# A change to a kernel

A Trainium2 kernel in Tile. Each change is traced through the code before it is run; then its result is given, and at the end why.

## The inputs

From the reference program:

~~~python
D_MODEL = 1024
BATCH = 1
SEQ = 1024
DEPTH = 2
DEC_BATCH = 1
DEC_SEQ = 32
PAST_LEN = 512
CHUNK = 64
Q_BLOCK = 128
MLA_HEADS = 4
MLA_NOPE = 64
MLA_ROPE = 32
MLA_V = 64
MLA_Q_LORA = 384
MLA_KV_LORA = 256
ROPE_THETA = 10000.0
GDN_HEADS = 4
GDN_DK = 128
GDN_DV = 128
CONV_W = 4
FOX_HEADS = 4
FOX_HD = 64
FOX_BIAS_INIT = 3.0
N_MEM = 256
MEM_HEADS = 4
MEM_HD = 128
D_FF = 4 * D_MODEL
ALPHA = (2 * DEPTH) ** 0.25
BETA = (8 * DEPTH) ** -0.25
LN_EPS = 1e-5
RMS_EPS = 1e-6
GDN_QK = GDN_HEADS * GDN_DK
GDN_V = GDN_HEADS * GDN_DV
GDN_CONV_DIM = 2 * GDN_QK + GDN_V
FOX_W = FOX_HEADS * FOX_HD
MLA_W = MLA_HEADS * MLA_V
MIX_WIDTH = MLA_W + GDN_V + FOX_W
MEM_W = MEM_HEADS * MEM_HD
IN_SPLITS = (MLA_Q_LORA, MLA_KV_LORA + MLA_ROPE, GDN_QK, GDN_QK, GDN_V, GDN_V, GDN_HEADS, GDN_HEADS,
             FOX_W, FOX_W, FOX_W, FOX_HEADS)
IN_DIM = sum(IN_SPLITS)
kernel_name = 'hybrid_streaming_encoder_step'
~~~

The reference program's inputs, by name, type and shape:

~~~text
x_prompt: float32 [1, 1024, 1024]
x_sample: float32 [1, 32, 1024]
cache_mla_ckv: float32 [2, 1, 512, 256]
cache_mla_kpe: float32 [2, 1, 512, 32]
cache_fox_k: float32 [2, 1, 512, 4, 64]
cache_fox_v: float32 [2, 1, 512, 4, 64]
cache_fox_logf: float32 [2, 1, 512, 4]
state_gdn: float32 [2, 1, 4, 128, 128]
state_gdn_conv: float32 [2, 1, 3, 1536]
cache_mem_k: float32 [2, 1, 256, 4, 128]
cache_mem_v: float32 [2, 1, 256, 4, 128]
mem_prompt: float32 [1, 256, 1024]
ln_in_g: float32 [1024]
ln_in_b: float32 [1024]
w_in: float32 [2, 1024, 3500]
qa_g: float32 [2, 384]
kva_g: float32 [2, 256]
w_uq: float32 [2, 384, 384]
w_ukv: float32 [2, 256, 512]
gdn_conv_w: float32 [2, 4, 1536]
gdn_a_log: float32 [2, 4]
gdn_dt_bias: float32 [2, 4]
gdn_norm_g: float32 [2, 128]
fox_bf: float32 [2, 4]
w_out: float32 [2, 1024, 1024]
w_xq: float32 [2, 1024, 512]
w_mk: float32 [2, 1024, 512]
w_mv: float32 [2, 1024, 512]
w_xo: float32 [2, 512, 1024]
w_ff1: float32 [2, 1024, 4096]
w_ff2: float32 [2, 4096, 1024]
ln_g: float32 [2, 3, 1024]
ln_b: float32 [2, 3, 1024]
~~~

## The kernel

This version passes the check below. Parts that the changes do not touch are left out, as marked.

~~~python
import math
from contextlib import ExitStack
import numpy as np
import concourse.bass as bass
import concourse.tile as tile
from concourse import mybir
F32 = mybir.dt.float32
F32R = mybir.dt.float32r
BF16 = mybir.dt.bfloat16
AF = mybir.ActivationFunctionType
ALU = mybir.AluOpType
AX = mybir.AxisListType
D = 1024
SEQ = 1024
NS = 32
T = SEQ + NS
PAST = 512
DEPTH = 2
NCH = 3
CW = T // NCH
CHUNKS = [(i * CW, CW) for i in range(NCH)]
HT, QT = T // 2, T // 4
EARLY = 4
ROW = 1062
H = 4
NT = SEQ // 128
ALPHA = (2 * DEPTH) ** 0.25
NEG = -1e30
P_LNG, P_LNB, P_QAG, P_KVG, P_CW, P_GNG, P_AL, P_B12, P_LAYER = 0, 24, 48, 51, 53, 101, 102, 106, 118
P_ING, P_INB, P_N = 2 * P_LAYER, 2 * P_LAYER + 8, 2 * P_LAYER + 16
C_ID, C_U, C_MG, C_EY1, C_FXS, C_HB, C_N = 0, 128, 256, 384, 416, 448, 450
def weave(a, b, n):
    for _ in a:
        for _ in range(n):
            next(b, None)
    for _ in b:
        pass
class Net:
    def __init__(self, ctx, tc, I, O):
        self.tc, self.nc, self.I, self.O = tc, tc.nc, I, O
        self.sb = ctx.enter_context(tc.tile_pool(name="sb", bufs=1))
        self.pp = ctx.enter_context(tc.tile_pool(name="pp", bufs=1, space=bass.MemoryType.PSUM))
        self.dp = ctx.enter_context(tc.tile_pool(name="dp", bufs=1, space=bass.MemoryType.DRAM))
        self.n = 0
        self.last_pv = []
        self.nsc = self.ncp = self.nps = 0
        self.todo = None
    BUFS = dict(u=6, r=6, k=1, x=4, q=3, gq=1, m=4, ln=2, S=3, sv=1, sqk=2, ws=2)
    PSUM = dict(w=3, s=2, t=1, o=2)
    def nm(self, s):
        self.n += 1
        return f"{s}_{self.n}"
    def tl(self, tag, shape, dt=F32, name="t", bufs=None):
        return self.sb.tile(list(shape), dt, tag=tag, bufs=bufs or self.BUFS[tag], name=self.nm(name))
    def col(self, name, n, bufs=1):
        return self.sb.tile([128, n], F32, tag="c_" + name, bufs=bufs, name=self.nm(name))
    def ps(self, tag):
        return self.pp.tile([128, 512], F32, tag=tag, bufs=self.PSUM[tag], name=self.nm("ps" + tag))
    def const(self, shape, dt, name):
        return self.sb.tile(shape, dt, tag=name, bufs=1, name=name)
    def dram(self, name, shape, dt=F32):
        return self.dp.tile(shape, dt, name=self.nm(name), tag=name, bufs=2)
    def split(self, hi, lo, src, eng=None):
        self.nc.scalar.copy(hi, src)
        (eng or self.nc.vector).tensor_sub(lo, src, hi.bitcast(F32))
    def mm3(self, ps, lhs, rhs, first, last):
        mm = self.nc.tensor.matmul
        mm(ps, lhs[0], rhs[0], start=first, stop=False)
        mm(ps, lhs[0], rhs[1], start=False, stop=False)
        return mm(ps, lhs[1], rhs[0], start=False, stop=last)
    def unit(self, src, cols=1024, tags="ww"):
        lo, hi = (self.tl(t, [128, 1024], F32R, name="wu", bufs=8 if t == "w" else None) for t in tags)
        for c in range(0, cols, 512):
            raw = self.tl("ws", [128, 512], name="ws")
            self.nc.sync.dma_start(raw, src[:, c:c + 512])
            self.split(hi[:, c:c + 512], lo[:, c:c + 512], raw)
        return hi, lo
    def k3(self, u, nk):
        return [a.rearrange("p (k m) -> p k m", k=nk) for a in u]
    def rsqrt(self, out, x, eps, scale=1.0):
        self.nc.scalar.activation(out, x, AF.Ln, bias=eps, scale=scale)
        self.nc.scalar.activation(out, out, AF.Exp, scale=-0.5)
    def par(self, l, off, i=0):
        c = l * P_LAYER + off + i
        return self.prm[:, c:c + 1]
    def consts(self):
        nc, I = self.nc, self.I
# ... lines 88 to 112 left out
        nc.vector.memset(self.eps6, 1e-6)
    def layer_norm(self, Y, g, b, X, c, dst, pe="", n=4, last=False):
        nc = self.nc
        c0 = c * CW
        cs = slice(c0, c0 + CW)
        y = lambda k: Y[k // 4][:, k % 4, cs]
        total = lambda ps, x, k=0, n=1: nc.tensor.matmul(ps[:, :CW], self.o1024, x, start=k == 0, stop=k == n - 1)
        pm = self.ps("o")
        if "s" in pe:
            for k in range(8):
                total(pm, y(k), k, 8)
        else:
            s = self.tl("ln", [128, CW], name="lns")
            nc.vector.tensor_add(s, y(0), y(1))
            for k in range(2, 8):
                nc.vector.tensor_add(s, s, y(k))
            total(pm, s)
        pv = self.ps("o")
        a = None
        some = [(k // 4, slice(k % 4, k % 4 + n)) for k in range(0, 8, n)]
        wide = lambda x: x[:, None, :].to_broadcast([128, n, CW])
        for j, (i, kn) in enumerate(some):
            nc.vector.tensor_sub(Y[i][:, kn, cs], Y[i][:, kn, cs], wide(pm[:, :CW]))
            for k in range(n * j, n * j + n):
                q = self.tl("q" if a else "ln", [128, CW], name="lnq")
                nc.scalar.activation(q, y(k), AF.Square)
                if "q" in pe:
                    total(pv, q, k, 8)
                elif k:
                    nc.vector.tensor_add(a, a, q)
                a = a or q
        if "q" not in pe:
            total(pv, a)
        rs = self.tl("q", [128, CW], name="lnr")
        self.rsqrt(rs, pv[:, :CW], self.eps5)
        for j, (i, kn) in enumerate(some):
            Yk = Y[i][:, kn, cs]
            nc.vector.tensor_mul(Yk, Yk, wide(rs))
            for k in range(n * j, n * j + n):
                if X is None and c == NCH - 1 and k % 2:
                    nc.vector.tensor_scalar(y(k), y(k), g[:, k:k + 1], b[:, k:k + 1], ALU.mult, ALU.add)
                else:
                    nc.scalar.activation(y(k), y(k), AF.Identity, bias=b[:, k:k + 1], scale=g[:, k:k + 1])
            if X is not None:
                hi, lo = (x[i][:, kn, cs] for x in X)
                self.split(hi, lo, Yk)
        if dst is not None:
            for i in range(2):
                (nc.sync if last else nc.gpsimd).dma_start(dst[:, 4 * i:4 * i + 4, cs], Y[i][:, :, cs])
    def new_x(self):
        return [[self.tl("u", [128, 4, ROW], F32R, name="X") for _ in range(2)] for _ in range(2)]
    def new_y(self, src, fill=True):
        Y = [self.tl("u", [128, 4, ROW], name="Y") for _ in range(2)]
        if fill:
            for c in range(NCH):
                self.fill_y(Y, src, c)
        return Y
    def fill_y(self, Y, src, c):
        cs = slice(c * CW, (c + 1) * CW)
        for i in range(2):
            self.nc.sync.dma_start(Y[i][:, :, cs], src[:, 4 * i:4 * i + 4, cs])
    def proj(self, W, rhs, nk, evict, chunks=range(NCH), order=None):
        for c in chunks:
            ps = self.ps("w")
            order = order or range(nk)
            for k in order:
                self.mm3(ps[:, :CW], [a[:, k, :] for a in W], rhs(k, c), k == order[0], k == order[-1])
            evict(c, ps[:, :CW])
    def xr(self, X):
        return lambda k, c: [x[k // 4][:, k % 4, c * CW:(c + 1) * CW] for x in X]
    def silu(self, y, n):
        nc = self.nc
        t = self.tl("x", [128, ROW], name="sg")[:, :n]
        nc.scalar.activation(t, y, AF.Exp, scale=-1.0)
        nc.scalar.activation(t, t, AF.Ln, bias=1.0)
        nc.scalar.activation(t, t, AF.Exp, scale=-1.0)
        nc.vector.tensor_mul(y, y, t)
    def gates(self, l, misc):
        nc = self.nc
        S = lambda name, n=36: self.col(name, n)
        pt = self.ps("t")
        for t in range(NT + 1):
            n = 128 if t < NT else NS
            nc.tensor.transpose(pt[:n, 32 * t:32 * t + 32], misc[64:96, 128 * t:128 * t + n], self.ident[64:96, 64:96])
        tmp = self.tl("r", [128, 7, 108], name="gt")
        x, ab, e, u, ru, lu, mn = (tmp[:, i, 0:108] for i in range(7))
# ... lines 199 to 237 left out
        G = S("G")
# ... lines 239 to 241 left out
        GL = S("GL")
        nc.vector.tensor_copy(GL, pg[:, 36:72])
        eG, eGL, dk = S("eG"), S("eGL"), S("dk")
        nc.scalar.activation(eG, G, AF.Exp)
        nc.scalar.activation(eGL, GL, AF.Exp)
        nc.vector.tensor_sub(dk, GL, G)
        nc.scalar.activation(dk, dk, AF.Exp)
        pr = self.ps("t")
        nc.tensor.transpose(pr[:36, :128], G, self.ident)
        gr = self.tl("m", [128, 128], name="gr")
        nc.scalar.copy(gr[:36], pr[:36, :128])
        gd = self.dram("gd", [36, 128])
        nc.scalar.dma_start(gd, gr[:36])
        return dict(G=v3(G), eG=v3(eG), eGL=v3(eGL), dk=v3(dk), beta=b3, gd=gd, logf=f3)
    def gdn_proj(self, l, h, X, more=(), park=False):
        nc, I, O = self.nc, self.I, self.O
        if park:
            far = self.dram("qkvz", [4, 128, ROW])
            row = lambda j: self.tl("x", [128, ROW], name="yp")
        else:
            out = self.tl("u", [128, 4, ROW], name="qkvz")
            row = lambda j: out[:, j]
        xps = []
        def conv(j):
            ct = 4 * j + h
            xp = xps[j]
            nc.gpsimd.dma_start(O["conv"][l, 0, ct], xp[:, 1024:1027])
            nc.gpsimd.dma_start(O["conv"][l, 1, ct], xp[:, 1059:1062])
            y = row(j)[:, :1059]
            cw = lambda i: self.par(l, P_CW, 4 * ct + i)
            nc.scalar.activation(y, xp[:, 0:1059], AF.Copy, scale=cw(0))
            for i in range(1, 4):
                nc.vector.scalar_tensor_tensor(y, xp[:, i:i + 1059], cw(i), y, ALU.mult, ALU.add)
            self.silu(y, 1059)
            if park:
                nc.gpsimd.dma_start(far[j, :, :1059], y)
        def evict(j):
            def fn(c, ps):
                xp = xps[j]
                c0 = c * CW
                n = min(CW, SEQ - c0)
                nc.scalar.copy(xp[:, 3 + c0:3 + c0 + n], ps[:, :n])
                if c == 0:
                    nc.vector.memset(xp[:, 0:3], 0.0)
                    nc.scalar.dma_start(xp[:, 1027:1030], I["conv_past"][l, 4 * j + h])
                if n < CW:
                    nc.scalar.copy(xp[:, 1030:1062], ps[:, n:])
            return fn
        if more:
            jobs = list(more)
            for j in range(3):
                xps.append(self.tl("xr"[j % 2], [128, ROW], name="xp"))
                jobs.append((self.k3(self.unit(I["w_in"][l, 4 * h + j]), 8), evict(j)))
            for c in range(NCH):
                for W, ev in jobs:
                    self.proj(W, self.xr(X), 8, ev, [c])
            for j in range(3):
                conv(j)
        else:
            for j in range(3):
                xps.append(self.tl("x", [128, ROW], name="xp"))
                self.proj(self.k3(self.unit(I["w_in"][l, 4 * h + j]), 8), self.xr(X), 8, evict(j))
                if j:
                    conv(j - 1)
        W = self.k3(self.unit(I["w_in"][l, 4 * h + 3]), 8)
        z = row(3)
        self.proj(W, self.xr(X), 8, lambda c, ps: nc.scalar.copy(z[:, c * CW:(c + 1) * CW], ps))
        if not more:
            conv(2)
        self.silu(z[:, :T], T)
        if not park:
            return out
        nc.gpsimd.dma_start(far[3, :, :T], z[:, :T])
# ... lines 315 to 320 left out
    def gdn_norms(self, ssk, beta):
        nc = self.nc
        n = ssk.shape[-1]
        rk, irk, nb2 = (self.col(a, 8, bufs=2)[:, :n] for a in ("drk", "dirk", "dnb2"))
        self.rsqrt(rk, ssk, self.eps6)
        nc.vector.scalar_tensor_tensor(irk, ssk, 1e-6, rk, ALU.add, ALU.mult)
        nc.vector.tensor_mul(nb2, rk, rk)
        nc.vector.scalar_tensor_tensor(nb2, nb2, -1.0, beta, ALU.mult, ALU.mult)
        return irk, nb2
    def gdn_rq(self, q):
        nc = self.nc
        sq = self.tl("r", [128, ROW], name="sq")
        nc.scalar.activation(sq[:, :SEQ], q[:, :SEQ], AF.Square)
        ps = self.ps("s")
        for t in range(NT):
            g, a = t % 4, t // 4
            nc.tensor.matmul(ps[32 * g:32 * g + 32, 128 * a:128 * a + 128], self.ones[:, 0:32], sq[:, 128 * t:128 * t + 128],
                             start=True, stop=True, tile_position=(0, 32 * g))
        for a in range(2):
            m = self.tl("m", [128, 128], name="ssq")
            nc.scalar.copy(m, ps[:, 128 * a:128 * a + 128])
            nc.tensor.transpose(ps[:, 256 + 128 * a:384 + 128 * a], m, self.ident)
        rq = self.col("drq", 8, bufs=2)
        self.rsqrt(rq, ps[:, 256:512].rearrange("p (t n) -> p t n", n=32)[:, :, 0], self.eps6)
        nc.vector.tensor_scalar_mul(rq, rq, 128.0 ** -0.5)
        return rq
    def substitute(self, L, W, pr):
        nc = self.nc
        for j in range(15):
            m = 15 - j
            nc.vector.tensor_mul(pr[:, :, :m], L[:, j:j + 1, j + 1:].to_broadcast([128, 8, m]),
                                 W[:, :, j:j + 1].to_broadcast([128, 8, m]))
            nc.vector.tensor_add(W[:, :, j + 1:], W[:, :, j + 1:], pr[:, :, :m])
# ... lines 354 to 357 left out
        ps = lambda: self.ps("s")[:p, :32 * nt].rearrange("p (t n) -> p t n", t=nt)
# ... lines 359 to 362 left out
        py = ps()
# ... lines 364 to 384 left out
    def gdn_inverse(self, Nt, beta):
# ... lines 386 to 388 left out
        W, pr, L = v(inv[:, 0:128], 8), v(inv[:, 128:256], 8), v(inv[:, 256:512], 16)
        R, TTw, T64 = v(inv[:, 0:256]), v(inv[:, 256:512]), v(inv[:, 512:1024])
        T, Z = T64[:, :, 0:32], T64[:, :, 32:64]
        TT, D, B = Nt, T, pr
# ... lines 393 to 419 left out
        py = self.level(Z, T, TTw, R, 4, NT)
# ... lines 421 to 433 left out
        for t in range(NT):
            Q = T64[:, t, 0:32]
# ... lines 436 to 451 left out
    def token_major(self, out, src, cols, n, scale):
        nc = self.nc
        for t in range(0, len(cols), 4):
            m = min(4, len(cols) - t)
            pt = self.ps("t")
            for i in range(m):
                c = cols[t + i]
                nc.tensor.transpose(pt[:n, 128 * i:128 * i + 128], src[:, c:c + n], self.ident)
            for i in range(m):
                nc.scalar.activation(out[:n, t + i], pt[:n, 128 * i:128 * i + 128], AF.Copy, scale=scale[:n, t + i:t + i + 1])
        return out
    def gdn_step(self, S, kT, qT, TT, Pt, kd, vs, eG, eGL, nb2, o, n, first=False):
        nc = self.nc
        m = lambda: self.tl("m", [128, 128], name="m")
# ... lines 466 to 510 left out
    def gdn_head(self, l, h, gt, y):
# ... lines 512 to 524 left out
        S = None
        for t in range(NT):
            cs = slice(128 * t, 128 * t + 128)
            S = self.gdn_step(S, k[:, cs], q[:, cs], TT[:, t], Pt[:, t], kd[:, t], vs[:, t],
# ... lines 529 to 532 left out
        nc, I, O = self.nc, self.I, self.O
        n = NS
        sq = self.tl("r", [128, H, 2, NS], name="ssq")
# ... lines 536 to 548 left out
        Gb, Nt, TT, W = (w[:, j] for j in range(4))
# ... lines 550 to 563 left out
        at = lambda a: a[:n, None, :].to_broadcast([n, H, 32])
# ... lines 565 to 575 left out
        nc, I, O = self.nc, self.I, self.O
# ... lines 577 to 632 left out
    def attend(self, heads, V, scale, tl, c0):
# ... lines 634 to 649 left out
        for h, pieces in enumerate(heads):
            P = self.tl("r", [128, ROW], name="P")
# ... lines 652 to 664 left out
    def later(self, fn):
        todo, self.todo = self.todo, fn
        if todo:
            todo()
    def attend_out(self, Ps, kts, r, V, tl, c0):
        nc, tc = self.nc, self.tc
        po = self.ps("o")
        with tc.issue_after(self.last_pv[-2]) if len(self.last_pv) > 1 else ExitStack():
            for k0 in range(0, kts, 2):
                ks = range(k0, min(k0 + 2, kts))
                pt = self.ps("s")
                PT = self.tl("x", [128, 2, 2, 128], name="PT")
# ... lines 677 to 693 left out
    def mask(self, ps, m):
        self.nc.tensor.matmul(ps, self.idb, m, start=False, stop=True)
    def attend_sample(self, kk, q, kn, K, Vn, Vp, mask, scale, tl0):
        nc = self.nc
# ... lines 698 to 703 left out
        P = self.tl("k", [128, ROW], name="sP")
# ... lines 705 to 719 left out
        PT = self.wt([128, 5, 128], "sPT")
        def transposed():
            pt = self.ps("s")
            p2 = self.ps("s")
            for t in range(4):
                nc.tensor.transpose(pt[:, 128 * t:128 * t + 128], P[:, 512 + 128 * t:640 + 128 * t], self.ident)
            nc.tensor.transpose(p2[:n, 0:128], P[:, 0:n], self.ident)
            nc.scalar.copy(PT[:, 0:4], pt)
            nc.vector.tensor_copy(PT[:n, 4], p2[:n, 0:128])
        def out():
            po = self.ps("o").rearrange("p (a n) -> p a n", a=2)
            for h in range(H):
                o = po[64 * (h % 2):64 * (h % 2) + 64, h // 2, 0:n]
                cs = slice(32 * h, 32 * h + 32)
                pos = (0, 64 * (h % 2))
                for i in range(4):
                    nc.tensor.matmul(o, Vp(i, h), PT[:, i, cs], start=i == 0, stop=False, tile_position=pos)
                nc.tensor.matmul(o, Vn[:n, h], PT[:n, 4, cs], start=False, stop=True, tile_position=pos)
            raw = self.tl("q", [128, 2, n], name="mxs")
            nc.scalar.copy(raw, po[:, :, 0:n])
            nc.scalar.dma_start(self.mix[tl0:tl0 + 2, :, SEQ:T].rearrange("a p n -> p a n"), raw)
# ... lines 741 to 744 left out
        nc.scalar.activation(a, raw[:, 0], AF.Square)
        for i in range(1, n):
            q = self.tl("q", [128, CW], name="rmq")
            nc.scalar.activation(q, raw[:, i], AF.Square)
            nc.vector.tensor_add(a, a, q)
        pv = self.ps("w")
        nc.tensor.matmul(pv[:, :CW], self.o1024, a, start=True, stop=True)
        rs = self.tl("q", [128, CW], name="rmr")
        self.rsqrt(rs, pv[:, :CW], self.eps6, scale=D / (128.0 * n))
        for i in range(n):
            nc.vector.scalar_tensor_tensor(raw[:, i], raw[:, i], g[:, i:i + 1], rs, ALU.mult, ALU.mult)
    def wt(self, shape, name, dt=F32):
        return self.tl("w", shape, dt, name=name, bufs=8)
    def raw_unit(self, src, cols=1024):
        t = self.tl("w", [128, 1024], name="wr", bufs=8)
        self.nc.sync.dma_start(t[:, :cols], src)
        return t
    def mla_lora(self, l, X):
        I, L0 = self.I, l * P_LAYER
        self.mqd = self.dram("mqd", [H, 96, 2, T])
        self.mkd = self.dram("mkd", [2, 128, 2, SEQ])
        self.mvd = self.dram("mvd", [T, 256])
        self.mqs = self.tl("sqk", [128, H, NS], name="qs")
        self.mks = self.tl("sqk", [128, H, NS], name="ks")
        todo = ()
        for i0, n, g, up in ((20, 3, P_QAG, self.up_q), (23, 2, P_KVG, self.up_kv)):
            if n == 3:
                U = [self.raw_unit(I["w_uq"][l, hp], 768) for hp in range(2)]
            else:
                U = self.raw_unit(I["w_ukv"][l])
            W = [self.k3(self.unit(I["w_in"][l, i0 + i]), 8) for i in range(n)]
            for c in range(NCH):
                raw = self.tl("x", [128, 3, CW], name="lora")
                for i in range(n):
                    self.proj(W[i], self.xr(X), 8, lambda c, ps: self.nc.scalar.copy(raw[:, i], ps), [c])
                    if i == 0 and todo:
                        todo[0]()
                if todo:
                    todo[1]()
                todo = (lambda raw=raw, n=n, g=g: self.rms_chunk(raw, n, self.prm[:, L0 + g:L0 + g + n]),
                        lambda raw=raw, U=U, c=c, up=up: up(l, U, raw, c))
        for f in todo:
            f()
    def up_q(self, l, U, raw, c):
# ... lines 789 to 792 left out
        for h in range(H):
            W = U[h // 2][:, 384 * (h % 2):384 * (h % 2) + 384].rearrange("p (k m) -> p k m", k=3)
# ... lines 795 to 797 left out
            b = self.tl("x", [128, 2, CW], F32R, name="qf")
            hi, lo = b[:, 0], b[:, 1]
            u, f = hi.bitcast(F32), lo.bitcast(F32)
            nc.scalar.copy(f[0:64], ps[0:64, :CW])
            nc.vector.tensor_mul(f[64:96], ps[64:96, :CW], tab[64:96])
            nc.vector.tensor_mul(u[64:96], ps[96:128, :CW], tab[96:128])
            nc.vector.tensor_add(f[64:96], f[64:96], u[64:96])
            if c == NCH - 1:
                nc.vector.tensor_copy(self.mqs[0:96, h], f[0:96, CW - NS:])
            self.split(hi[0:96], lo[0:96], f[0:96])
            nc.gpsimd.dma_start(self.mqd[h, :, :, cs], b[0:96].bitcast(F32))
    def up_kv(self, l, U, raw, c):
# ... lines 810 to 833 left out
    def mla_past(self, l):
        nc, I = self.nc, self.I
        self.mkp = self.dram("mkp", [2, 128, PAST])
        self.mvp = self.dram("mvp", [PAST, 256])
        U = self.raw_unit(I["w_ukv"][l])
# ... lines 839 to 849 left out
        for t in range(4):
# ... lines 851 to 856 left out
            yield
    def kpe(self, l, misc):
        nc, I, O = self.nc, self.I, self.O
        tab = self.tl("r", [128, ROW], name="tab")
# ... lines 861 to 876 left out
    def park_v(self, dst, ps, n=128):
        f = self.tl("q", [128, 256], name="vb")
        self.nc.scalar.copy(f[:n], ps[:n, :256])
        self.nc.gpsimd.dma_start(dst, f[:n])
        return f
    def load_v(self, src):
        V = [self.wt([128, 4, 256], "V") for _ in range(2)]
        for i, v in enumerate(V):
            self.nc.sync.dma_start(v, src[512 * i:512 * i + 512].rearrange("(t p) d -> p t d", p=128))
        return V
    def sample_v(self, src, name):
        v = self.tl("sv", [128, H, 64], name=name)
        self.nc.sync.dma_start(v[:NS].rearrange("p h d -> p (h d)"), src)
        return v
    def mla_head(self, h):
        A = self.tl("u", [128, 4, ROW], F32R, name="mlaA")
        hr = slice(64 * (h % 2), 64 * (h % 2) + 64)
        self.nc.sync.dma_start(A[0:96, 0:2, :T].bitcast(F32), self.mqd[h])
        self.nc.sync.dma_start(A[0:64, 2:4, :SEQ].bitcast(F32), self.mkd[h // 2, hr])
        self.nc.sync.dma_start(A[64:96, 2:4, :T].bitcast(F32), self.kped)
        return A
    def mla_sample(self, l):
        nc, I = self.nc, self.I
        K = [self.wt([128, 2, 512], "mlaK") for _ in range(2)]
        for hp in range(2):
            nc.sync.dma_start(K[hp][0:64], self.mkp[hp].rearrange("(a p) n -> p a n", a=2))
            for hh in range(2):
                nc.sync.dma_start(K[hp][64:96, hh], I["kpe_past"][l])
        Vp = self.wt([128, 4, H, 64], "mlaVp")
        nc.sync.dma_start(Vp.rearrange("p t h d -> p t (h d)"), self.mvp.rearrange("(t p) d -> p t d", p=128))
        Vn = self.sample_v(self.mvd[SEQ:T], "mlaVn")
        return lambda: self.attend_sample(96, self.mqs, self.mks, lambda h: K[h // 2][0:96, h % 2], Vn, lambda i, h: Vp[:, i, h],
                                          None, 96.0 ** -0.5, 0)
    def mla_attend(self, hp, A, V, b):
        def scores(a, q0, lo, hi):
            w = max(hi - lo, 256)
            def fn(ps):
                diag = hi == q0 + 128
                self.mm3(ps, [a[0:96, i, q0:q0 + 128] for i in range(2)],
                         [a[0:96, 2 + i, lo:lo + w] for i in range(2)], True, not diag)
                if diag:
                    self.mask(ps[:, hi - lo - 128:hi - lo], self.mmla)
            return hi - lo, w, fn
        self.attend_pair(scores, A, V, 96.0 ** -0.5, hp, hp, b)
    def attend_pair(self, scores, A, V, scale, hp, tl, b):
        ke = 128 * b + 128
        cut = (0, ke) if ke <= 512 else (0, ke // 2, ke)
        heads = [[scores(a, 128 * b, lo, hi) for lo, hi in zip(cut, cut[1:])] for a in A[2 * hp:2 * hp + 2]]
        self.attend(heads, [V[t // 4][:, t % 4, 128 * hp:128 * hp + 128] for t in range(NT)], scale, tl, 128 * b)
    def fox_proj(self, l, X):
        nc, I, O = self.nc, self.I, self.O
# ... lines 928 to 930 left out
        for i in range(4):
            W = self.k3(self.unit(I["w_in"][l, 16 + i]), 8)
# ... lines 933 to 960 left out
    def fox_cum(self, l, gt):
        nc, I = self.nc, self.I
# ... lines 963 to 978 left out
        F = self.col("F", 52)
# ... lines 980 to 1010 left out
    def fox_sample(self, l):
        nc, I, f = self.nc, self.I, self.frd
        ld = nc.sync.dma_start
        K = [self.wt([128, 2, 512], "foxK") for _ in range(2)]
# ... lines 1015 to 1032 left out
    def fox_attend(self, hp, A, V, b):
        nc = self.nc
        def scores(a, q0, lo, hi):
            w = max(hi - lo, 256)
            def fn(ps):
                diag = hi == q0 + 128
                qc = slice(q0, q0 + 128)
                nc.tensor.matmul(ps, a[:, 0, qc], a[:, 2, lo:lo + w], start=True, stop=False)
                nc.tensor.matmul(ps, a[0:68, 1, qc], a[0:68, 3, lo:lo + w], start=False, stop=not diag)
                if diag:
                    self.mask(ps[:, hi - lo - 128:hi - lo], self.mfox)
            return hi - lo, w, fn
        self.attend_pair(scores, A, V, 64.0 ** -0.5, hp, 6 + hp, b)
    def add_proj(self, Y, units, nk, rhs, ms, chunks=range(NCH), first=True, order=None):
        nc = self.nc
        for m in ms:
            def evict(c, ps):
                y = Y[m // 4][:, m % 4, c * CW:(c + 1) * CW]
                if first:
                    nc.vector.scalar_tensor_tensor(y, y, ALPHA, ps, ALU.mult, ALU.add)
                else:
                    nc.vector.tensor_add(y, ps, y)
            self.proj(units[m], rhs, nk, evict, chunks, order)
    def pair_units(self, src):
        U = []
        for u in range(4):
            a = [x.rearrange("p (m k n) -> p m k n", m=2, k=4) for x in self.unit(src[u])]
            U += [[x[:, i] for x in a] for i in range(2)]
        return U
    def mem_load(self):
        M = [self.tl("r", [128, 4, 256], name="ms") for _ in range(2)]
        for i in range(2):
            self.nc.sync.dma_start(M[i], self.I["memT"][:, 4 * i:4 * i + 4])
        return M
    def mem_kv(self, l, M):
        nc, I, O = self.nc, self.I, self.O
        self.kvd[l] = self.dp.tile([128, H, 768], F32, name=f"kvd_{l}", tag=f"kvd_{l}", bufs=1)
        mt = lambda k: M[k // 4][:, k % 4]
        for h in range(H):
            W = self.raw_unit(I["w_mk"][l, h]).rearrange("p (k m) -> p k m", k=8)
            ps = self.ps("w")
            for k in range(8):
                nc.tensor.matmul(ps[:, :256], W[:, k], mt(k), start=k == 0, stop=k == 7)
            f = self.tl("q", [128, 256], name="mk")
            nc.scalar.copy(f, ps[:, :256])
            nc.gpsimd.dma_start(O["mem_k"][l, h], f)
            b = self.tl("x", [128, 2, 256], F32R, name="mkv")
            self.split(b[:, 0], b[:, 1], f)
            nc.gpsimd.dma_start(self.kvd[l][:, h, 0:512], b.rearrange("p i n -> p (i n)").bitcast(F32))
            yield
        for i in range(2):
            W = [self.raw_unit(I["w_mv"][l, i, j]).rearrange("p (k m) -> p k m", k=4) for j in range(2)]
            ps = self.ps("w").rearrange("p (t n) -> p t n", t=2)
            for t in range(2):
                for k in range(8):
                    nc.tensor.matmul(ps[:, t], mt(k)[:, 128 * t:128 * t + 128], W[k // 4][:, k % 4], start=k == 0, stop=k == 7)
            f = self.tl("q", [128, 2, 256], name="mv")
            nc.scalar.copy(f, ps)
            nc.gpsimd.dma_start(O["mem_v"][l, :, 256 * i:256 * i + 256].rearrange("(t p) n -> p t n", p=128), f)
            for t in range(2):
                nc.gpsimd.dma_start(self.kvd[l][:, 2 * i:2 * i + 2, 512 + 128 * t:640 + 128 * t],
                                    f[:, t].rearrange("p (h n) -> p h n", h=2))
            yield
    def mem_scores(self, q, KV, c):
        nc = self.nc
        scale = 128.0 ** -0.5
        P = self.tl("q", [128, 2, 256], name="mP")
        st = self.col("msm", 4, 4)
        mx, sm = st[:, 0:2], st[:, 2:4]
        ps = self.ps("w").rearrange("p (b n) -> p b n", b=2)
        for b in range(2):
            self.mm3(ps[:, b], [x[:, c + 128 * b:c + 128 * b + 128] for x in q], (KV[:, 0], KV[:, 1]), True, True)
        nc.vector.tensor_reduce(mx, ps, axis=AX.X, op=ALU.max)
# ... lines 1106 to 1112 left out
    def mem_out(self, P, KV, out):
# ... lines 1114 to 1118 left out
        PT = self.tl("x", [128, 512], name="mPT")
# ... lines 1120 to 1126 left out
    def mem_sample(self, l, qs, out):
        nc, I = self.nc, self.I
        n = NS
        scale = 128.0 ** -0.5
        KV = self.tl("u", [128, H, 2, 256], name="KVs")
        nc.sync.dma_start(KV, I["mem_past"][l])
        ps = self.ps("w")
        for h in range(H):
            nc.tensor.matmul(ps[n * h:n * h + n, :256], qs[:, h], KV[:, h, 0], start=True, stop=True, tile_position=(0, n * h))
        P = self.tl("q", [128, 256], name="msP")
# ... lines 1137 to 1146 left out
        PT = self.tl("q", [128, 256], name="msPT")
# ... lines 1148 to 1158 left out
    def operand(self, his, los):
        rows = []
        for kinds in (his, los):
            row = []
            for kind in kinds:
                n = 4 // len(his) if kind in "rxk" else 1
                t = self.sb.tile([128, n, HT], F32R, tag=dict(g="gq", s="samp").get(kind, kind),
# ... lines 1166 to 1174 left out
        at = lambda k, c: [r[k][0][:, r[k][1], c * QT:(c + 1) * QT] for r in rows]
        return parts, at
    def large(self):
        t = self.tl("u", [128, 2, 4, HT], F32R, name="X")
        return [(k, 2, t[:, 0, k:k + 2], t[:, 1, k:k + 2]) for k in (0, 2)], lambda k, c: [t[:, s, k, c * QT:(c + 1) * QT] for s in range(2)]
    def split_block(self, parts, B):
        for k, n, hi, lo in parts:
            self.split(hi, lo, B[:, k:k + n])
    def blocks(self, Y):
        return [[Y[i][:, :, n * HT:(n + 1) * HT] for n in range(2)] for i in range(2)]
    def first_blocks(self, Y):
        X = []
        for i, kinds in enumerate((("rr", "rr"), ("rr", "xx"))):
            parts, at = self.operand(*kinds)
            self.split_block(parts, self.blocks(Y)[i][0])
            X.append(at)
        return X
# ... lines 1192 to 1195 left out
        def sub(out, a, b, eng=self.nc.vector):
            for h in halves:
                eng.tensor_sub(out[:, h], a[:, h], b[:, h])
# ... lines 1199 to 1210 left out
    def mix_weights(self, src, first=False):
# ... lines 1212 to 1216 left out
        def split(x):
            t = self.wt([128, 2, 512], "wu", F32R)
            self.split(t[:, 0], t[:, 1], x)
            return t.rearrange("p s (k m) -> p s k m", k=4)
        W = [None, None] if first else [split(A11), split(A12)]
# ... lines 1222 to 1227 left out
    def block_product(self, w, x):
        ps = {}
        for c in range(2):
            ps[c] = self.ps("wsowsowt"[self.nps % 8])[:, :QT]
            self.nps += 1
            for k in range(4):
                self.mm3(ps[c], w(k), x(k, c), k == 0, k == 3)
        return ps
    def ffn_first(self, l, X):
# ... lines 1237 to 1239 left out
        for j in range(EARLY):
            W = self.k3(self.unit(self.I["w_ff1"][l, 2 * j]), 8)
# ... lines 1242 to 1253 left out
    def ffn_up(self, l, X, W):
        nc, I = self.nc, self.I
        for j in range(16):
            if j:
                W = self.mix_weights(I["w_ff1"][l, 2 * j:2 * j + 2], j < EARLY)
            def product(i):
                ps.update(self.block_product(lambda k: [W[i][:, s, k] for s in range(2)], X[i]))
            def plus(out, x):
                for c in range(2):
                    nc.vector.tensor_add(out[:, c], ps[c], x[:, c])
            def square(i, n, x, c=0):
                nc.scalar.activation(x, x, AF.Relu)
                nc.scalar.activation(x, x, AF.Square)
                m = x.shape[1] * QT
                nc.gpsimd.dma_start(self.hid[2 * j + i, :, n * HT + c * QT:n * HT + c * QT + m], x.rearrange("p c n -> p (c n)"))
            new = lambda: self.tl("q", [128, 2, QT], name="ff")
# ... lines 1270 to 1302 left out
    def ffn_down(self, l, Y, norm):
        nc, I = self.nc, self.I
        for g in range(8):
            hid = []
            for j in range(4):
                if g % 2:
                    lo, hi = (self.tl(t, [128, ROW], F32R, name="hid")[:, :T] for t in ("rr", "rr", "rx", "xx")[j])
                else:
                    if j % 2 == 0:
                        two = self.tl("u", [128, 4, ROW], F32R, name="hid")
                    lo, hi = (two[:, 2 * (j % 2) + i, :T] for i in range(2))
                nc.sync.dma_start(lo.bitcast(F32), self.hid[4 * g + j])
                self.split(hi, lo, lo.bitcast(F32))
                hid.append((hi, lo))
            rhs = lambda k, c: [x[:, c * CW:(c + 1) * CW] for x in hid[k]]
            if g < 7:
                for u in range(4):
                    a = [x.rearrange("p (m k n) -> p m k n", m=2, k=4) for x in self.unit(I["w_ff2"][l, g, u])]
                    self.add_proj(Y, {2 * u + i: [x[:, i] for x in a] for i in range(2)}, 4, rhs, (2 * u, 2 * u + 1), first=g == 0)
            else:
                U = self.pair_units(I["w_ff2"][l, g])
                for c in range(NCH):
                    self.add_proj(Y, U, 4, rhs, range(8), [c], first=False)
                    norm(c)
    def layer(self, l, X, xd, last):
        nc, I, O = self.nc, self.I, self.O
        L0 = l * P_LAYER
        self.mix = self.dram("mix", [8, 128, T])
        self.samp = self.tl("samp", [128, H, 4, NS], name="samp", bufs=1)
        M = self.mem_load()
        W = self.k3(self.unit(I["w_misc"][l]), 8)
        misc = self.tl("x", [128, ROW], name="misc")
        y = self.gdn_proj(l, 0, X, [(W, lambda c, ps: nc.scalar.copy(misc[:, c * CW:(c + 1) * CW], ps))])
        for _ in self.mem_kv(l, M):
            pass
        gt = self.gates(l, misc)
        self.kpe(l, misc)
        self.fox_cum(l, gt)
        self.gdn_head(l, 0, gt, y)
        y = self.gdn_proj(l, 1, X)
        self.gdn_head(l, 1, gt, y)
        for h in (2, 3):
            y = self.gdn_proj(l, h, X, park=True)
            self.gdn_head(l, h, gt, y)
        TT, Gb = self.gdn_sample(l, gt)
# ... lines 1348 to 1350 left out
        A = [self.mla_head(h) for h in range(H)]
        ms = self.mla_sample(l)
        step = self.gdn_sample_step(l, gt, TT, Gb)
        for hp in range(2):
            rest = ()
            for b in range(NT):
                self.mla_attend(hp, A, Vm, b)
                if hp == 1 and b == 1:
                    rest = ms()
                elif rest:
                    rest[0]()
                    rest = rest[1:]
                if hp and b > 1:
                    next(step, None)
        for _ in step:
            pass
        Vf = self.load_v(self.fvd)
        A = [self.fox_head(h) for h in range(H)]
        fs = self.fox_sample(l)
        rest = ()
        for hp in range(2):
            for b in range(NT):
                self.fox_attend(hp, A, Vf, b)
                if hp == 0 and b == 3:
                    rest = fs()
                elif rest:
                    rest[0]()
                    rest = rest[1:]
        self.later(None)
        M = self.new_x()
        U = {}
        order = (2, 3, 4, 5, 0, 1, 6, 7)
        def load(ks, c0, c1):
            cs = slice(c0 * CW, c1 * CW)
            for k in ks:
                nc.sync.dma_start(M[1][k // 4][:, k % 4, cs].bitcast(F32), self.mix[k, :, cs])
        def split(c):
            cs = slice(c * CW, (c + 1) * CW)
            for k in order[::2]:
                hi, lo = (x[k // 4][:, k % 4:k % 4 + 2, cs] for x in M)
                self.split(hi, lo, lo.bitcast(F32))
        def units(m0, m1):
            for m in range(m0, m1):
                U[m] = self.k3(self.unit(I["w_out"][l, m], tags="ww" if m < 4 else ("rr", "rr", "rr", "xx")[m - 4]), 8)
# ... lines 1395 to 1398 left out
        Y = self.new_y(xd, False)
        self.fill_y(Y, xd, 0)
        units(4, 8)
        load(order[:], 1, 2)
        self.fill_y(Y, xd, 1)
        split(1)
        load(order[:], 2, 3)
        self.fill_y(Y, xd, 2)
        split(2)
        X = M
        xd = self.dram("xd", [128, 8, T])
        for c in range(NCH):
            self.add_proj(Y, U, 8, self.xr(M), range(8), [c], order=order)
            self.layer_norm(Y, *self.lnp(L0, 0), X, c, xd, ("","","")[c])
        U = [self.k3(self.unit(I["w_xq"][l, h]), 8) for h in range(H)]
        q = [[self.tl("rrrkrrrx"[4 * x + h], [128, ROW], F32R, name="xq") for x in range(2)] for h in range(H)]
        qs = self.tl("sqk", [128, H, NS], name="xqs")
        def evict(h):
            def fn(c, ps):
                cs = slice(c * CW, (c + 1) * CW)
                nc.scalar.copy(q[h][0][:, cs], ps)
                nc.vector.tensor_sub(q[h][1][:, cs], ps, q[h][0][:, cs].bitcast(F32))
                if c == NCH - 1:
                    nc.scalar.copy(qs[:, h], ps[:, CW - NS:])
            return fn
        for c in range(NCH):
            for h in range(H):
                self.proj(U[h], self.xr(X), 8, evict(h), [c])
        KV = self.tl("u", [128, H, 768], F32R, name="KV")
# ... lines 1428 to 1430 left out
        M = [self.tl("u", [128, H, ROW], F32R, name="mo") for _ in range(2)]
        rest = self.mem_sample(l, qs, [x[:, :, SEQ:T] for x in M])
        Y = self.new_y(xd)
        for g in range(4):
            for h in range(H):
                P = self.mem_scores(q[h], kv[h], 256 * g)
                self.later(lambda P=P, h=h, g=g: self.mem_out(P, kv[h], [x[:, h, 256 * g:256 * g + 256] for x in M]))
                if g > 0:
                    next(rest, None)
        self.later(None)
        U = self.pair_units(I["w_xo"][l])
        X = []
        yd = self.dram("yd", [128, 8, T])
        for c in range(NCH):
            self.add_proj(Y, U, 4, lambda k, c: [x[:, k, c * CW:(c + 1) * CW] for x in M], range(8), [c])
            self.layer_norm(Y, *self.lnp(L0, 1), None, c, yd, ("", "", "sq")[c])
            if c == 1:
                X = self.first_blocks(Y)
        self.ffn_first(l, X)
        W = self.mix_weights(I["w_ff1"][l, 0:2], True)
        self.ffn_up(l, self.mix_blocks(Y, X), W)
        Y = self.new_y(yd)
        Xn = None if last else self.new_x()
        xd = O["y"].rearrange("(k p) t -> p k t", p=128) if last else self.dram("xd", [128, 8, T])
        self.ffn_down(l, Y, lambda c: self.layer_norm(Y, *self.lnp(L0, 2), Xn, c, xd, "sq" if last and c == NCH - 1 else "", 2 if last and c == NCH - 1 else 4, last))
        return Xn, xd
    def lnp(self, L0, i):
        g, b = L0 + P_LNG + 8 * i, L0 + P_LNB + 8 * i
        return self.prm[:, g:g + 8], self.prm[:, b:b + 8]
    def run(self):
        with self.tc.manual_schedule(engines={mybir.EngineType.SP}):
            self.consts()
            Y = self.new_y(self.I["xT"], True)
            X = self.new_x()
            xd = self.dram("xd", [128, 8, T])
            self.kvd = {}
            for c in range(NCH):
                self.layer_norm(Y, self.prm[:, P_ING:P_ING + 8], self.prm[:, P_INB:P_INB + 8], X, c, xd, ("sq", "s", "s")[c])
            for l in range(DEPTH):
                X, xd = self.layer(l, X, xd, l == DEPTH - 1)
_OUTS = dict(y=(D, T), ckv=(DEPTH, 256, T), kpe=(DEPTH, 32, T), fk=(DEPTH, 256, T), fv=(DEPTH, T, 256),
             logf=(DEPTH, T, H), gdn=(DEPTH, 2, H, 128, 128), conv=(DEPTH, 2, 12, 128, 3),
             mem_k=(DEPTH, H, 128, 256), mem_v=(DEPTH, 256, 512))
def _constants():
    i = np.arange(128)
    up = i[:, None] <= i[None, :]
    neg = np.float32(NEG)
    cst = np.zeros((128, C_N), np.float32)
    cst[:, C_ID:C_ID + 128] = np.eye(128)
    cst[:, C_U:C_U + 128] = up
    cst[:, C_MG:C_MG + 128] = np.where(up, 0, neg)
    msk = np.concatenate([np.where((i[None, :] // 64) <= (i[:, None] // 64), 0, neg),
# ... lines 1483 to 1491 left out
    msk = np.concatenate([msk, np.tile(np.concatenate(lev, 1), (4, 1)).astype(np.float32)], 1)
    cst[:, C_EY1:C_EY1 + 32] = np.tile(np.eye(32), (4, 1))
# ... lines 1494 to 1502 left out
def _layout(x):
    A = {k: np.asarray(v) for k, v in x.items()}
    out = {}
    out["cst"], out["msk"], out["tab"], out["eye"] = _constants()
    def fm(a):
        return a.reshape(-1, 128, a.shape[-1]).transpose(1, 0, 2)
    tok = np.concatenate([A["x_prompt"][0], A["x_sample"][0]], 0)
    out["xT"] = fm(tok.T)
    out["memT"] = fm(A["mem_prompt"][0].T)
    def mtiles(w, cols):
        cols = np.asarray(cols)
        w = np.concatenate([w, np.zeros((w.shape[0], 1), w.dtype)], 1)[:, cols]
        k = w.shape[0] // 128
        return w.reshape(k, 128, -1, 128).transpose(2, 1, 0, 3).reshape(-1, 128, k * 128)
    o_cq, o_kv, o_kpe, o_gq, o_gk, o_gv, o_gz = 0, 384, 640, 672, 1184, 1696, 2208
# ... lines 1518 to 1524 left out
    kp = o_kpe + r(32)
    misc = list(kp) + list(np.roll(kp, 16)) + list(o_ga + r(4)) + list(o_gb + r(4)) + list(o_ff + r(4))
    misc += [-1] * (128 - len(misc))
    L = range(DEPTH)
    w_in = A["w_in"]
    out["w_in"] = np.stack([mtiles(w_in[l], cols) for l in L])
    out["w_misc"] = np.stack([mtiles(w_in[l], misc)[0] for l in L])
    out["w_fv"] = np.stack([w_in[l][:, o_fv:o_fv + 256].reshape(2, 4, 128, 256).transpose(0, 2, 1, 3).reshape(2, 128, 1024) for l in L])
    uq = []
    for h in range(H):
        uq += list(96 * h + r(96)) + list(96 * h + 64 + np.roll(r(32), 16))
    out["w_uq"] = np.stack([mtiles(A["w_uq"][l], uq).reshape(2, 2, 128, 384).transpose(0, 2, 1, 3).reshape(2, 128, 768) for l in L])
    ukv = A["w_ukv"].reshape(DEPTH, 2, 128, H, 128)
    kpart, vpart = ukv[..., :64].reshape(DEPTH, 2, 128, 256), ukv[..., 64:].reshape(DEPTH, 2, 128, 256)
    out["w_ukv"] = np.concatenate([p.transpose(0, 2, 1, 3).reshape(DEPTH, 128, 512) for p in (kpart, vpart)], 2)
    for k in ("w_out", "w_xq", "w_mk", "w_ff1"):
        out[k] = np.stack([mtiles(A[k][l], r(A[k].shape[2])) for l in L])
    out["w_mv"] = A["w_mv"].reshape(DEPTH, 2, 4, 128, 2, 256).transpose(0, 4, 1, 3, 2, 5).reshape(DEPTH, 2, 2, 128, 1024)
    out["w_xo"] = np.stack([mtiles(A["w_xo"][l], r(D)).reshape(4, 2, 128, 512).transpose(0, 2, 1, 3).reshape(4, 128, 1024) for l in L])
    out["w_ff2"] = np.stack([np.stack([mtiles(A["w_ff2"][l][512 * g:512 * g + 512], r(D)).reshape(4, 2, 128, 512)
# ... lines 1545 to 1553 left out
    out["prm"] = np.concatenate(prm, 1)
    out["conv_past"] = A["state_gdn_conv"][:, 0].reshape(DEPTH, 3, 12, 128).transpose(0, 2, 3, 1)
    out["state"] = A["state_gdn"][:, 0]
    out["ckv_past"] = A["cache_mla_ckv"][:, 0].reshape(DEPTH, PAST, 2, 128).transpose(0, 3, 2, 1)
    out["kpe_past"] = A["cache_mla_kpe"][:, 0].transpose(0, 2, 1)
    out["fk_past"] = A["cache_fox_k"][:, 0].reshape(DEPTH, PAST, 2, 128).transpose(0, 2, 3, 1)
    out["fv_past"] = A["cache_fox_v"][:, 0].reshape(DEPTH, PAST, 256)
    out["logf_past"] = A["cache_fox_logf"][:, 0].reshape(DEPTH, 4, 128, H).transpose(0, 2, 3, 1).reshape(DEPTH, 128, 16)
    mk = A["cache_mem_k"][:, 0].transpose(0, 3, 2, 1)
    mv = A["cache_mem_v"][:, 0].reshape(DEPTH, 2, 128, H, 128).transpose(0, 2, 3, 1, 4).reshape(DEPTH, 128, H, 256)
    out["mem_past"] = np.stack([mk, mv], 3)
    return {k: np.ascontiguousarray(v, dtype=np.float32) for k, v in out.items()}
def kernel(**inputs):
# ... lines 1567 to 1570 left out
    arrays, I, O = {}, {}, {}
    for name, a in _layout(inputs).items():
        arrays[f"in_{name}_dram"] = a
        I[name] = nc.dram_tensor(f"in_{name}_dram", a.shape, F32, kind="ExternalInput").ap()
    for name, shape in _OUTS.items():
        O[name] = nc.dram_tensor(f"out_{name}_dram", shape, F32, kind="ExternalOutput").ap()
# ... lines 1577 to 1595 left out
~~~

## The check

Each version is built for the chip and then run in the instruction-level simulator with its race detector on. The run must end, and the outputs must be finite and agree with the reference within bounds. A version can fail by a data race, a semaphore race, a deadlock, NaN or inf, wrong values, a read of memory that it has not written, or a refusal by the build. The simulator fills memory that was never written with NaN and refuses most reads of bytes that still belong to an earlier tile. Tile gives a tile its slot at its first write; tiles of one tag take their slots in the order in which the code first writes them, while other ready work may be reordered; a deadlock over slots is found when the kernel is built. The race detector takes semaphore waits and drains, with what follows from them, as order. Queue order serves between TensorE's matmuls and transposes, except in the row-tile case below; on another engine it does not order a compute instruction's write after an earlier compute instruction's read, whatever the distance. It also counts as data races, when nothing orders them, two engines on one PSUM bank and 32-partition quadrant, reads included; two matmuls from different row tiles of one tiling mode into one bank and quadrant; and two Pool instructions in which different Q7 cores both read or both write the same 16 partitions, the cores being counted from each operand's start partition. A wait on an engine's compute instruction covers its earlier compute instructions. Most reads of SBUF or PSUM bytes last written under another tensor's name are refused, padding included.

## Change 1, to the kernel above

~~~diff
--- before.py
+++ after.py
@@ -69,7 +69,7 @@
         mm(ps, lhs[0], rhs[1], start=False, stop=False)
         return mm(ps, lhs[1], rhs[0], start=False, stop=last)
     def unit(self, src, cols=1024, tags="ww"):
-        lo, hi = (self.tl(t, [128, 1024], F32R, name="wu", bufs=8 if t == "w" else None) for t in tags)
+        lo, hi = (self.tl(t, [128, 1024], F32R, name="wu", bufs=7 if t == "w" else None) for t in tags)
         for c in range(0, cols, 512):
             raw = self.tl("ws", [128, 512], name="ws")
             self.nc.sync.dma_start(raw, src[:, c:c + 512])
@@ -754,9 +754,9 @@
         for i in range(n):
             nc.vector.scalar_tensor_tensor(raw[:, i], raw[:, i], g[:, i:i + 1], rs, ALU.mult, ALU.mult)
     def wt(self, shape, name, dt=F32):
-        return self.tl("w", shape, dt, name=name, bufs=8)
+        return self.tl("w", shape, dt, name=name, bufs=7)
     def raw_unit(self, src, cols=1024):
-        t = self.tl("w", [128, 1024], name="wr", bufs=8)
+        t = self.tl("w", [128, 1024], name="wr", bufs=7)
         self.nc.sync.dma_start(t[:, :cols], src)
         return t
     def mla_lora(self, l, X):
~~~

### Trace

1. Diff, in order.
   - Hunk 1, `unit`: tiles of tag "w" are requested with `bufs=7` instead of 8. Other tags keep `BUFS`.
   - Hunk 2, `wt`: tag "w", 8 to 7.
   - Hunk 3, `raw_unit`: tag "w", 8 to 7.
   - No shape, index, engine or PSUM tag changes. The SBUF tag "w" loses one slot of 1024 × 4 = 4096 bytes per partition.

2. Space and consistency. All three printed "w" requesters now say 7, so they agree with each other. The pool shrinks, so no space question arises. The PSUM tag "w" is a different pool and stays at `w=3`.

3. Order of slot taking inside `unit`. `lo, hi = (...)` creates both tiles, but a slot goes out at first write. `split` writes `hi` by `scalar.copy` first, then `lo` by `tensor_sub`. In a run of four "ww" units, the first writes are hi0, lo0, hi1, lo1, hi2, lo2, hi3, lo3. The eighth is lo3.

4. Does any place hold eight at once? `gdn_proj` with `more`: misc W (2 tiles) plus three units (6) makes 8, all used in `for c in range(NCH): for W, ev in jobs`. With 7 slots, lo of job 3 waits until job 0's tiles are last read, at c=2.
   - Job 3 at c=0 can start its group with `lhs[0]`, then stops at `lhs[1]`, holding one PSUM "w" slot.
   - c=1 jobs 0 to 2 pass through the other two slots. Job 3 at c=1 holds a second.
   - c=2 job 0 uses the third and finishes, which frees a "w" tile for lo3.
   - This place alone can be untangled if the scheduler lets later matmul groups pass. It is not a certain deadlock.

5. `w_xq` has the same shape: four units, three chunks, and stuck groups c0h3 and c1h3 with one PSUM slot left for c2h0. Again not certain. The `w_out` units 0..3 also hold eight. Some lines around them are left out, and nothing is claimed there.

6. `mla_lora`, first pass (n=3). `U` is two `raw_unit` tiles and `W` is three units: 2 + 6 = 8. The seven slots hold U0, U1, hi0, lo0, hi1, lo1, hi2, and lo2 has none.
   - c=0: i=0 and i=1 finish. i=2 stops at its first `lhs[1]` matmul, so `raw[:, 2]` of chunk 0 is never evicted.
   - c=1: i=0 runs, then `todo[0]()` is `rms_chunk` on chunk 0. It squares `raw[:, i]` up to i=2 into `a`, takes `pv = self.ps("w")`, and its only first write is the matmul reading `a`. That waits for the chunk 0 eviction.
   - Tiles of one tag are first written in code order, so c=1 i=1's PSUM tile cannot be written before `pv`. Nor can c=2 i=0's.
   - hi0 and lo0 are released only after c=2 i=0, hi1 and lo1 after c=2 i=1, and U0 and U1 only after `up_q` of chunk 2.

7. Can anything break that ring? lo2 needs a slot. Every holder is released only after c=2 work, which is behind `pv`. `pv` is behind chunk 0's i=2, which needs lo2. Reordering of ready work cannot help, because each edge is data or slot order. The call to `mla_lora` is in left-out lines of `layer`, but `mqd` and `mvd`, which only it creates in print, are used by `mla_head` and `mla_sample`.

8. Cross-check on fully printed calls, `pair_units(I["w_xo"][l])`: four units, eight tiles, `add_proj(..., range(8), [c])` for each chunk. lo3 is missing, and it serves m=6 and m=7.
   - c0m6 and c0m7 each start and stop, holding PSUM slots 1 and 2.
   - c1m0..m5 pass through slot 3, then c1m6 stops in it.
   - c1m7 has no slot. c2m0 and c2m1, whose reads would release unit 0, come after it in tag order.
   - The ring closes here too. `ffn_down` at g == 7 repeats it.

9. Other kinds of failure. No unordered access or semaphore is introduced, since the tile framework adds release waits for any `bufs`. No values change.

10. Weighing. Steps 6 and 8 each give a cycle independent of schedule. The one in `mla_lora` comes first in code order. Since slots are assigned at build, the forecast is that scheduling stops with a deadlock over slots before any simulation.

Verdict before the run: it deadlocks (chance of passing: 3 in 100).

### Result

The version deadlocked.

~~~text
DeadlockException: Deadlock detected!
Tile wu_668_4317 (needed by I-4322, InstTensorTensor from kernel.py::65) is waiting for a slot of tag 'w' of pool 'sb' (bufs=7); all of that tag's slots are held by wr_658_4293, wr_659_4295, wu_660_4297, wu_661_4298, wu_664_4307, wu_665_4308, wu_669_4318.
Tile rms_696_4578 (needed by I-4579, InstActivation from kernel.py::745) is waiting for a slot of tag 'ln' of pool 'sb' (bufs=2); all of that tag's slots are held by rms_678_4433, tabc_685_4501.
If the tiles on a line above must be live at the same time, raise bufs= for their tag or give some of them another tag.
  line 1577, in kernel: with _tile.TileContext(nc) as tc:
~~~

## Trying a fix

Step 6 found this fault: `wu_668_4317` is lo2, refused at the `tensor_sub` of line 65. The holders `wr_658_4293` and `wr_659_4295` are U, the four `wu_660` to `wu_665` tiles are units 0 and 1, and `wu_669_4318` is hi2. The `ln` line follows from it.

~~~diff
--- before.py
+++ after.py
@@ -292,5 +292,5 @@
             for j in range(3):
                 xps.append(self.tl("xr"[j % 2], [128, ROW], name="xp"))
-                jobs.append((self.k3(self.unit(I["w_in"][l, 4 * h + j]), 8), evict(j)))
+                jobs.append((self.k3(self.unit(I["w_in"][l, 4 * h + j], tags="wk" if j == 2 else "ww"), 8), evict(j)))
             for c in range(NCH):
                 for W, ev in jobs:
@@ -773,5 +773,5 @@
             else:
                 U = self.raw_unit(I["w_ukv"][l])
-            W = [self.k3(self.unit(I["w_in"][l, i0 + i]), 8) for i in range(n)]
+            W = [self.k3(self.unit(I["w_in"][l, i0 + i], tags="wk" if i == 2 else "ww"), 8) for i in range(n)]
             for c in range(NCH):
                 raw = self.tl("x", [128, 3, CW], name="lora")
@@ -1057,5 +1057,5 @@
         U = []
         for u in range(4):
-            a = [x.rearrange("p (m k n) -> p m k n", m=2, k=4) for x in self.unit(src[u])]
+            a = [x.rearrange("p (m k n) -> p m k n", m=2, k=4) for x in self.unit(src[u], tags="wk" if u == 3 else "ww")]
             U += [[x[:, i] for x in a] for i in range(2)]
         return U
@@ -1392,5 +1392,5 @@
         def units(m0, m1):
             for m in range(m0, m1):
-                U[m] = self.k3(self.unit(I["w_out"][l, m], tags="ww" if m < 4 else ("rr", "rr", "rr", "xx")[m - 4]), 8)
+                U[m] = self.k3(self.unit(I["w_out"][l, m], tags=("ww", "ww", "ww", "wk", "rr", "rr", "rr", "xx")[m]), 8)
         units(0, 4)
         load(order[:6], 0, 1)
@@ -1411,5 +1411,5 @@
             self.add_proj(Y, U, 8, self.xr(M), range(8), [c], order=order)
             self.layer_norm(Y, *self.lnp(L0, 0), X, c, xd, ("","","")[c])
-        U = [self.k3(self.unit(I["w_xq"][l, h]), 8) for h in range(H)]
+        U = [self.k3(self.unit(I["w_xq"][l, h], tags="wx" if h == 3 else "ww"), 8) for h in range(H)]
         q = [[self.tl("rrrkrrrx"[4 * x + h], [128, ROW], F32R, name="xq") for x in range(2)] for h in range(H)]
         qs = self.tl("sqk", [128, H, NS], name="xqs")
~~~

Each printed set of eight weight tiles now takes seven slots of `w` and one idle slot of `k`, or of `x` for `w_xq`, where `q` needs `k`. A `k` slot holds 4248 bytes against 4096, so those tags do not grow. The entry to the second `mla_lora` pass needs 2 + 5 = 7. The risk is left-out code: `mix_weights` may hold eight `w` tiles, and a left-out line may use `k` meanwhile. Chance of passing: 66 in 100.

The patched version passed the check.

The patched version passes, so seven "w" slots suffice at every place the build reaches, left-out lines such as those of `mix_weights` included; it was not run on a chip. It cures the fault and keeps all three `bufs=7` lines. One price is an overlap: in `pair_units` for `w_xo`, for one, the "k" tile waits for the last read of `q[3][0]`, so the "k" slot is not idle there, as the try called it. The hunk in `mla_lora` is the one that removes the reported fault. The five hunks ran together, so the run does not show whether each of the other four is needed.

## Why change 1 failed

The deciding rule stands under The check: a slot is given at first write, in code order within a tag. So a missing slot in the SBUF tag "w" can also hold back a later PSUM tile, and with it each read that would free a slot. Before the change, `bufs=8` met the demand of the n = 3 pass exactly, with none to spare. The cure is an eighth place for one of the eight tiles, and it need not be in tag "w": `lo, hi` take `tags` in that order, so "wk" puts hi2 in "k" and leaves the seventh "w" slot to lo2.

On a chip. The build stops while the instructions are being ordered, so no program exists and nothing reaches a chip.

The trace in hindsight. Step 6 decided it: its seven holders are those of the message. It closed the ring through `pv` and PSUM tag "w"; the message prints a wait on SBUF tag "ln", which the trace did not mention because that allocation in `rms_chunk` is left out. Both hang on chunk 0's missing i = 2. The result settles that `mla_lora` is reached, which step 7 could only infer, and that step 4's eight tiles did not stop the build first. Step 8's ring at `pair_units` was not run on its own. The patched version lacks it, having moved one tile of unit 3 to "k".

To carry over. When `bufs` of a shared tag is lowered, count for each user the tiles that are live together, and check whether a missing slot blocks work that must come before any release, be it through data, through slots or, as here, also through first-write order in another tag.
